# A change to a kernel

A Trainium2 kernel in raw Bass. Each change is traced through the code before it is run; then its result is given, and at the end why.

## The inputs

From the reference program:

~~~python
D_MODEL = 1024
BATCH = 1
SEQ = 512
DEPTH = 2
CHUNK = 64
Q_BLOCK = 128
RMS_EPS = 1e-6
ROPE_BASE = 10000.0
RET_HEADS = 8
RET_QK_DIM = D_MODEL // RET_HEADS
RET_V_DIM = 2 * RET_QK_DIM
RET_QK_WIDTH = RET_HEADS * RET_QK_DIM
RET_WIDTH = RET_HEADS * RET_V_DIM
RET_IN = 2 * RET_QK_WIDTH + 2 * RET_WIDTH
MLA_HEADS = 8
MLA_NOPE = 128
MLA_ROPE = 64
MLA_V = 128
MLA_WIDTH = MLA_HEADS * MLA_V
Q_LORA = 384
KV_LORA = 256
MLA_IN = Q_LORA + MLA_WIDTH
N_A_LAYERS = DEPTH // 2
N_B_LAYERS = DEPTH - N_A_LAYERS
CONV_WIDTH = 3
N_HEADS = 8
HEAD_DIM = D_MODEL // (2 * N_HEADS)
V_HEAD_DIM = 2 * HEAD_DIM
QK_WIDTH = N_HEADS * 2 * HEAD_DIM
V_WIDTH = N_HEADS * V_HEAD_DIM
D_FF = ((8 * D_MODEL // 3 + 127) // 128) * 128
PLE_DIM = 256
N_BUCKETS = 32
MAX_DISTANCE = 128
EPS = 1e-6
_drawn_inputs = setup_inputs
def setup_inputs(seed=0):
    out = dict(first_inputs(seed))
    for name, value in second_inputs(seed + 1).items():
        if name != "x":
            out[name + "_2"] = value
    return out
def setup_inputs(seed=0):
    import zlib
    import numpy as np
    out = dict(_drawn_inputs(seed))
    spreads = {}
    factors = {'g_q_lat': 3.591,
     'g_post_b': 3.555,
     'g_pre_ple_2': 19.901,
     'g_post_mix_2': 3.103,
     'g_post_ffn_2': 3.372,
     'g_post_ple_2': 3.399,
     'g_kv_2': 3.153,
     'g_subln_2': 4.283}
    for name, (base, spread) in spreads.items():
        noise = np.random.default_rng([zlib.crc32(name.encode()), seed]).standard_normal(out[name].shape)
        drawn = base * np.exp(spread * noise) if base else spread * noise
        out[name] = __import__('jax').numpy.asarray(drawn.astype(out[name].dtype))
    for name, factor in factors.items():
        out[name] = (out[name] * factor).astype(out[name].dtype)
    return out
~~~

## The kernel

This version passes the check below. Parts that the changes do not touch are left out, as marked.

~~~python
import math
import numpy as np
import concourse.bass as bass
from concourse import mybir
F32 = mybir.dt.float32
F32R = mybir.dt.float32r
I32 = mybir.dt.int32
ALU = mybir.AluOpType
ACT = mybir.ActivationFunctionType
AXX = mybir.AxisListType.X
P = 128
KD = 8
# ... lines 13 to 40 left out
WIDE = {
# ... lines 42 to 64 left out
    "dif": ("g_post_ple_2", 0, 4096, 0.5),
    "ffn1": ("g_post_mix_2", 8, 1024, 1.0),
    "ple1": ("g_post_ffn_2", 8, 1024, 1.0),
    "end": ("g_post_ple_2", 8, 4096, 0.5),
}
BEFORE = {"lat": "ret", "mix": "lat", "ffn0": "mix", "ple0": "ffn0", "dif": "ple0", "ffn1": "dif", "ple1": "ffn1",
          "end": "ple1"}
INPUTS_FREE = {
    "lat": {0: ("pe", "ret", "o", "h", 7, 1)},
    "mix": {0: ("pe", "lat", "pv", 7)},
    "ffn0": {0: ("pe", "mix", "p", 7, 2)},
    "ple0": {0: ("pe", "ffn0", "up", 21, 1), 6: ("pe", "ple0", "proj", 2)},
    "dif": {0: ("pe", "ffn0", "o", 7)},
    "ffn1": {0: ("pe", "dif", "pv", 7)},
    "ple1": {0: ("pe", "ffn1", "up", 21, 1), 6: ("pe", "ple1", "proj", 2)},
}
SUMS_AT = 5
OUT = {"ret": ("w_out_a", 16), "lat": ("w_out_b", 8), "mix": ("w_sc_out_2", 8), "ffn0": ("w_ffn_down_2_0", NF),
       "dif": ("w_o_2", 8), "ffn1": ("w_ffn_down_2_1", NF)}
SPLIT = {"ret": 1, "lat": 2, "mix": 2, "ffn0": 1, "ple0": 2, "dif": 2, "ffn1": 1, "ple1": 2}
# ... lines 85 to 90 stand in the diff
    "head 7, c": [(3, 0), (3, 1)],
    "head 7, d": [(4, 0), (4, 1)],
    "head 7, e": [(5, 0), (5, 1)],
    "turn": [(k, m) for k in (0, 1) for m in (2, 3)],
    "values": [(k, m) for k in range(2, 6) for m in (2, 3)],
    "gated": [(6, m) for m in range(4)] + [(k, 4) for k in range(7)],
    "last": [(7, m) for m in range(5)],
}
DIF_OUT = {
    "head 7, a": [(0, 0), (1, 0)],
    "head 7, b": [(2, 0), (3, 0)],
    "head 7, c": [(4, 0)],
    "head 7, d": [(5, 0)],
    "turn": [(k, m) for k in range(2) for m in (1, 2, 3)],
    "values": [(k, m) for k in (2, 3, 4) for m in (1, 2, 3)],
    "sums": [(5, 1), (5, 2)],
    "root": [(5, 3)] + [(6, m) for m in range(4)],
    "spread": [(k, 4) for k in range(7)],
    "last": [(7, m) for m in range(5)],
}
def weight_order():
# ... lines 112 to 114 left out
    def wide(sets, K=KD):
        out.extend((name, k, c) for k in range(K) for name, c, _ in sets)
# ... lines 117 to 119 left out
        name, K = OUT[s]
# ... lines 121 to 211 left out
    def tick(self, sem, *events, by=1):
        self.n[sem] = self.n.get(sem, 0) + by
        if self.handles is None:
            for e in events:
                self.value[e] = (sem, self.n[sem])
            return None, by
        return self.handles[sem], by
    def at(self, *event):
        if self.handles is None:
            return None, 1
        sem, n = self.value[event]
        return self.handles[sem], n
# ... lines 224 to 232 left out
class Ring:
    def __init__(self, slots):
        self.slots, self.n = list(slots), 0
    def next(self):
        b = self.slots[self.n % len(self.slots)]
        self.n += 1
        return b
class Net:
# ... lines 241 to 243 left out
        self.tick, self.at = self.c.tick, self.c.at
        self.alloc()
        self.place, self.prior, self.smalls, self.smn, self.nheld = {}, {}, {}, 0, 0
        self.y_tenants = {}
        self.plan()
    def alloc(self):
# ... lines 250 to 270 left out
        self.bank = [Slot(ctx.enter_context(nc.psum_tensor(f"pb{i}", [P, 512], F32))[:, :]) for i in range(8)]
# ... lines 272 to 278 left out
        self.ret_z = fr(D0 + 6656, 16384)
# ... lines 280 to 331 left out
    def seat(self, slot, *key):
        self.place[key], self.prior[key] = slot.ap, slot.tenant
        slot.tenant = key
    def freed(self, *key):
        p = self.prior[key]
        return [] if p is None else [self.at("free", *p)]
    def plan(self):
# ... lines 339 to 349 left out
        self.ring = Ring(self.late_banks)
# ... lines 351 to 365 left out
            for k in range(HALF_STEPS):
                self.seat(tmp.next(), "t", s, "z", k)
        for k in range(1, KD):
            self.seat(tmp.next(), "t", s, "sq", k)
            if s != "ret" and k + 2 < KD:
                self.seat(tmp.next(), "t", s, "z", k + 2)
        self.seat(self.bank[7], "sums", s, "pre")
        self.seat(self.bank[6 if s == "ret" else 7], "spread", s, "pre")
    def plan_out(self, s, ring, between=None):
        for m in range(4):
            self.seat(ring.next(), s, "o", m)
        if between:
            between()
        for m in range(4, 8 - SPLIT[s]):
            self.seat(ring.next(), s, "o", m)
        for p in range(2):
            for m in range(8 - SPLIT[s], 8):
                self.seat(ring.next(), s, "o", m, p)
        for m in range(1, 8):
            self.seat(self.tmp.next(), "t", s, "osq", m)
# ... lines 386 to 392 stand in the diff
                seat(tmp.next(), "t", "ret", x, 0, n)
        for e in range(2):
            seat(tmp.next(), "t", "ret", "g", 0, e)
        for p in range(2):
# ... lines 397 to 407 stand in the diff
            if h < 7:
                for n in range(2):
                    seat(pr.next(), "ret", "qk", h + 1, n)
                    for x in "AB":
                        seat(tmp.next(), "t", "ret", x, h + 1, n)
            for i in range(2):
                seat(bank[5 + i], "ret", "o", "h", h, i)
            if h < 7:
                for p in range(2):
                    seat(pr.next(), "ret", "v", h + 1, p)
                for e in range(2):
                    seat(pr.next(), "ret", "g", h + 1, e)
                    seat(tmp.next(), "t", "ret", "g", h + 1, e)
        self.ring = Ring(bank[0:6])
        self.plan_out("ret", self.ring, lambda: turn(7))
    def plan_lat(self):
        tmp, seat, bank = self.tmp, self.seat, self.bank
        self.plan_entry("lat")
        seat(tmp.next(), "t", "lat", "mask")
        for m in range(2):
# ... lines 428 to 434 left out
        pr = Ring([bank[6]] + [self.ring.next() for _ in range(6)] + [bank[7]])
        for m in range(8):
            seat(pr.next() if m < 6 else bank[13 - m], "lat", "g", m)
            if m == 1:
                seat(pr.next(), "sums", "lat", "kv")
                for i in (1, 2):
                    seat(tmp.next(), "t", "lat", "cqsq", i)
            elif m == 4:
                seat(pr.next(), "spread", "lat", "kv")
                seat(pr.next(), "sums", "lat", "cq")
            seat(tmp.next(), "t", "lat", "tanh", m)
            if m == 5:
                for x in "rqk":
                    seat(pr.next(), "lat", x, 0)
                seat(pr.next(), "spread", "lat", "cq")
                for x in "kABq":
                    seat(tmp.next(), "t", "lat", x, 0)
        pr, srg, ptr = Ring(bank[0:2]), Ring(bank[2:5]), Ring(bank[5:7])
        probs = Ring(self.tmps[0:4])
        tm = Ring(self.tmps[4:6] + [Slot(self.R)])
        def rope(h):
            seat(pr.next(), "lat", "r", h)
            for x in "AB":
                seat(tm.next(), "t", "lat", x, h)
        def head(what, h):
            seat(pr.next(), "lat", what, h)
            seat(tm.next(), "t", "lat", what, h)
        def value(h):
            for p in range(2):
                seat(pr.next(), "lat", "v", h, p)
# ... lines 465 to 467 left out
        def turn(h, i):
            seat(ptr.next(), "lat", "t", h, i)
# ... lines 470 to 502 left out
    def plan_mix(self):
        seat = self.seat
        self.ring = pr = Ring(self.bank[0:6])
        self.plan_entry("mix")
        own, self.tmp = self.tmp, Ring(self.tmps + self.y_slots)
        for m in range(8):
            if m >= 2:
                for i in range(3):
                    seat(self.bank[6] if (m, i) == (2, 0) else pr.next(), "mix", "p", m, i)
# ... lines 512 to 519 left out
        self.plan_out("mix", pr)
    def plan_ffn(self, s, L):
        seat, pr = self.seat, self.ring
        self.plan_entry(s)
        own, self.tmp = self.tmp, Ring(self.tmps + self.y_slots)
# ... lines 525 to 527 left out
        for m in range(NF):
# ... lines 529 to 531 left out
            if m >= 3:
                for i in range(2):
                    seat(self.bank[6] if (m, i) == (3, 0) else pr.next(), s, "up", m, i)
# ... lines 535 to 542 left out
        self.plan_out(s, pr)
    def plan_ple(self, s):
        seat, pr = self.seat, self.ring
        self.plan_norm(s)
        for m in range(3):
            seat(pr.next(), s, "proj", m)
        wide = [pr.slots[(pr.n + n) % 6] for n in range(6)]
# ... lines 550 to 571 left out
    def plan_dif(self):
        seat, bank = self.seat, self.late_banks + self.bank[6:8]
        self.ring = Ring(bank[0:6])
# ... lines 575 to 578 left out
        pr, srg, ptr = Ring(bank[0:2]), Ring(bank[2:5]), Ring(bank[5:7])
        self.extra = [Slot(self.fd(4096, 512)), Slot(self.fd(4608, 512)), Slot(self.R2), Slot(self.acc[:, :])]
        own, self.tmp = self.tmp, Ring(self.tmps + self.extra)
        tmp = self.tmp
        def key(h):
            seat(pr.next(), "dif", "k", h)
            seat(tmp.next(), "t", "dif", "k", h)
        def value(c, p):
            seat(pr.next(), "dif", "v", c, p)
# ... lines 588 to 592 left out
        def turn(h, i):
            seat(ptr.next(), "dif", "t", h, i)
# ... lines 595 to 597 left out
        def sums_of(h):
            seat((srg if h < 7 else pr).next(), "dif", "hs", h)
        def finish(h):
            seat(pr.next(), "dif", "hr", h)
# ... lines 602 to 607 left out
        for h in range(8):
# ... lines 609 to 613 left out
            if h == 7:
                seat(bank[1], "dif", "o", 0)
                pr = Ring(bank[0:1])
# ... lines 617 to 675 left out
    def weights(self, pe, name, k, c, n=128):
        i = BLOCK[name, k, c]
        u = i // UNIT
        if i == 0:
            pe.wait_ge(*self.at("w_lo first"))
        elif u > self.pe_at and i >= 4:
            pe.wait_ge(*self.at("w_lo", u))
            self.pe_at = u
        w = 1024 * (u % RING) + 128 * (i % UNIT)
        return self.WH[:, w:w + n], self.WL[:, w:w + n], u
    def mm(self, pe, out, terms, first=True, last=True):
        n = len(terms)
        for i, (l, r) in enumerate(terms):
            m = pe.matmul(out, l, r, start=first and i == 0, stop=last and i == n - 1)
        return m
    def pe_tile(self, pe, key, name, c, K, xin, ready=None, between=None):
        for w in self.freed(*key):
            pe.wait_ge(*w)
        for k in range(K):
            wh, wl, u = self.weights(pe, name, k, c)
            if ready:
                pe.wait_ge(*self.at(*ready(k)))
            m = self.mm(pe, self.place[key], [(wh, xin(0, k)), (wh, xin(1, k)), (wl, xin(0, k))], k == 0, k == K - 1)
            done = [("pe", *key)] if k == K - 1 else []
# ... lines 700 to 708 stand in the diff
                wh, wl, u = self.weights(pe, name, k, c)
                if n == 0:
                    pe.wait_ge(*self.at(*ready(k)))
                m = self.mm(pe, self.place[keys[n]], [(wh, xin(0, k)), (wh, xin(1, k)), (wl, xin(0, k))], k == 0,
                            k == K - 1)
                done = [("pe", *keys[n])] if k == K - 1 else []
                m.then_inc(*self.tick("pe_proj", ("unit", u), *done))
            if k in between:
                between[k]()
    def pe_natural(self, pe, s, h, name, cs, K, xin, ready=None, halves=range(2), between=None):
        for p in halves:
            for w in self.freed(s, "v", h, p):
                pe.wait_ge(*w)
            for t in (2 * p, 2 * p + 1):
                sl = slice(128 * t, 128 * t + 128)
                out = self.place[s, "v", h, p][:, 256 * (t % 2):256 * (t % 2) + 256]
                for k in range(K):
                    wh, wl, u = self.weights(pe, name, k, cs[0], 256)
                    if ready:
                        pe.wait_ge(*self.at(*ready(k)))
                    m = self.mm(pe, out, [(xin(0, k)[:, sl], wh), (xin(0, k)[:, sl], wl), (xin(1, k)[:, sl], wh)],
                                k == 0, k == K - 1)
                    done = [("pe", s, "v", h, p)] if k == K - 1 and t % 2 else []
                    m.then_inc(*self.tick("pe_proj", ("unit", u), *done))
                if between and t % 2 == 0:
                    between()
# ... lines 735 to 754 left out
    def pe_sums(self, pe, key, ready, more=(), p=None):
        b, chunks, q = self.place["sums", *key], range(4) if p is None else (2 * p, 2 * p + 1), () if p is None else (p,)
        pe.wait_ge(*self.at(*ready))
        for w in self.freed("sums", *key):
            pe.wait_ge(*w)
        for c in chunks:
            sl = slice(128 * c, 128 * c + 128)
            m = pe.matmul(b[:, c:c + 1], self.acc[:, sl], self.ones[:, 0:1], start=True, stop=not more)
            for n, t in enumerate(more):
                if c == chunks[0]:
                    pe.wait_ge(*self.at("osq", *t, *q))
                m = pe.matmul(b[:, c:c + 1], self.place["t", t[0], "osq", t[1]][:, sl], self.ones[:, 0:1],
# ... lines 767 to 791 left out
    def dve_rsqrt(self, dve, key, a, y, done, out_scale=1.0):
# ... lines 793 to 808 left out
        dve.scalar_tensor_tensor(out=y, in0=u, scalar=q[3], in1=y, op0=ALU.add, op1=ALU.mult).then_inc(
            *self.tick("newton", done))
    def pe_half_sums(self, pe, s, p):
        b, first = BEFORE[s], 6 if (s, p) == ("end", 1) else 7
        self.pe_sums(pe, (s, "post", p), ("acc", b, "y", first - 1, p), [(b, m) for m in range(first, 8)], p)
# ... lines 814 to 818 left out
    def dve_scaled(self, dve, s, k, p):
        name, base, _, _ = POST[s]
        t, b = self.place["t", s, "z", k], BEFORE[s]
        key, first = (s, "post", p), 8 - SPLIT[b]
        if k == 0:
            dve.wait_ge(*self.at("spread", *key))
            if p == 0:
                dve.wait_ge(*self.at("y_kept", b, first - 1))
        if k == first and p == 0:
# ... lines 828 to 837 left out
    def dve_added(self, dve, s, k, p=None, made=None):
        q = () if p is None else (p,)
        dve.wait_ge(*self.at("scaled", s, k, *(q or made or ())))
        done = [("x", s, k), ("free", "t", s, "z", k)] if p != 0 else []
        dve.tensor_tensor(part(self.xt(k), p), part(self.xt(k), p), part(self.place["t", s, "z", k], p),
                          ALU.add).then_inc(*self.tick("added", ("x", s, k, *q), *done))
    def act_rounded(self, act, s, k, p=None):
        q = () if p is None else (p,)
        for g, (name, base, at) in enumerate(GAINS[s]):
# ... lines 847 to 866 left out
        for g, (name, base, at) in enumerate(GAINS[s]):
# ... lines 868 to 872 left out
    def pe_entry(self, pe, s):
        sets = [(name, c, self.xin(o)) for name, c, o in WIDE[s]]
        between = {}
        if BEFORE[s] not in OUT:
            between = {(0, 0, 5): lambda: self.pe_half_sums(pe, s, 1), (0, 2, 1): lambda: self.pe_half_spread(pe, s, 1)}
        elif not s.startswith("ple"):
            between = {(0, 0, 1): lambda: self.pe_half_sums(pe, s, 1), (0, 1, 2): lambda: self.pe_half_spread(pe, s, 1)}
        for p in range(2):
            for k in range(HALF_STEPS):
                for n, (name, c, xin) in enumerate(sets):
# ... lines 883 to 890 left out
                    self.mm(pe, part(self.place[key], p), [(wh, xh), (wh, xl), (wl, xh)], k == 0 and p == 0,
                            False).then_inc(*self.tick("pe_proj", ("unit", u)))
                    if (p, k, n) in between:
                        between[p, k, n]()
        self.pe_wide(pe, s, sets, [(s, "w", n) for n in range(len(sets))], KD, lambda k: ("xg", s, k),
                     {KD - 2: lambda: self.pe_sums(pe, (s, "pre"), ("acc", s, "x", 7)),
                      KD - 1: lambda: self.pe_spread(pe, (s, "pre"))}, HALF_STEPS)
    def dve_entry(self, dve, s, more, first=None, late=None):
# ... lines 899 to 908 left out
        for p in range(2):
            if p:
                self.dve_norm(dve, s, 1)
                if first:
                    self.lo_to(dve, first)
# ... lines 914 to 949 left out
    def act_entry(self, act, s, more, first=None, between=None, spare=None, late=None):
# ... lines 951 to 966 left out
        if first:
            self.hi_to(act, first)
        else:
            lead(0)
        if between:
            between()
        self.act_rounded(act, s, 0, 1)
        self.act_rounded(act, s, 1, 1)
        lead(0)
        self.act_square(act, s, 0)
        self.act_rounded(act, s, 2, 1)
        lead(1)
        self.act_square(act, s, 1)
        self.act_square(act, s, 2)
        for k in range(HALF_STEPS, KD):
            self.act_rounded(act, s, k)
            self.act_square(act, s, k)
            lead(k - 1)
        lead(KD - 1)
        self.hi_to(act, more)
# ... lines 987 to 995 stand in the diff
        after = [t for t in BEFORE if BEFORE[t] == s][0]
        halved = range(8 - SPLIT[s], 8)
        for m in range(first, halved[0]):
            self.pe_tile(pe, (s, "o", m), name, m, K, xin)
        for p in range(2):
            for m in halved:
                key = (s, "o", m, p)
                for w in self.freed(*key):
                    pe.wait_ge(*w)
                for k in range(K):
                    wh, wl, u = self.weights(pe, name, k, m)
                    xh, xl = part(xin(0, k), p), part(xin(1, k), p)
                    i = self.mm(pe, part(self.place[key], p), [(wh, xh), (wh, xl), (wl, xh)], k == 0, k == K - 1)
                    done = ([("pe", *key)] if k == K - 1 else []) + ([("pe", s, "o", 7)] if (p, m, k) == (1, 7, K - 1)
                                                                     else [])
                    i.then_inc(*self.tick("pe_proj", ("unit", u), *done))
                    if p and m == halved[0] and k == 1:
                        self.pe_half_sums(pe, after, 0)
                    if p and K * (m - halved[0]) + k == 8:
                        self.pe_half_spread(pe, after, 0)
    def pe_out_steps(self, pe, s, steps, xin, ready):
        name, K = OUT[s]
        for k, m in steps:
            key = (s, "o", m)
            if k == 0:
                for w in self.freed(*key):
                    pe.wait_ge(*w)
            wh, wl, u = self.weights(pe, name, k, m)
            pe.wait_ge(*self.at(*ready(k)))
            i = self.mm(pe, self.place[key], [(wh, xin(0, k)), (wh, xin(1, k)), (wl, xin(0, k))], k == 0, k == K - 1)
            done = [("pe", *key)] if k == K - 1 else []
            i.then_inc(*self.tick("pe_proj", ("unit", u), *done))
    def act_out(self, act, s, between, waits):
        name, K = OUT[s]
        for k in range(K):
            self.hi_to(act, BLOCK[name, k, 3])
            if k in between:
                between[k]()
        self.act_kept(act, s, waits)
    def act_kept(self, act, s, waits):
        name, K = OUT[s]
# ... lines 1037 to 1058 left out
        name, K = OUT[s]
        return BLOCK[name, K - 1, 6] if K == KD else BLOCK[name, K - 1 - UNIT, 7]
    def dve_out(self, dve, s, between):
        name, K = OUT[s]
        for k in range(K):
            self.lo_to(dve, BLOCK[name, k, 3])
            if k in between:
                between[k]()
        self.lo_to(dve, self.out_lead(s))
    def pool_out(self, pool, s):
        for m in range(1, 7):
            halved = s in SPLIT and m >= 8 - SPLIT[s]
            for p in (range(1 if (s, m) == ("ple1", 6) else 2) if halved else (None,)):
                pool.wait_ge(*self.at("osq", s, m, *(() if p is None else (p,))))
                pool.wait_ge(*self.at("acc", s, "y", m - 1))
                done = [("acc", s, "y", m)] if p is None else []
                done += [("acc", s, "y", m, x) for x in range(2) if p in (None, x)]
                done += [("free", "t", s, "osq", m)] if p != 0 else []
                acc = part(self.acc[:, :], p)
                pool.tensor_tensor(acc, acc, part(self.place["t", s, "osq", m], p), ALU.add).then_inc(
                    *self.tick("acc", *done))
    def load_out(self, sp, s):
        name, K = OUT[s]
        self.load_to(sp, BLOCK[name, K - 1, 7])
    def dve_rope(self, dve, t, key, bank, tab, tabw):
        A, B = self.place["t", t, "A", *key], self.place["t", t, "B", *key]
# ... lines 1085 to 1095 left out
    def pool_rope(self, pool, t, key):
        A, B = self.place["t", t, "A", *key], self.place["t", t, "B", *key]
# ... lines 1098 to 1100 left out
    def dve_tables(self, dve, tab, loaded, r, done, R=None):
# ... lines 1102 to 1105 left out
        dve.tensor_tensor(tab[:, 512:1024], tab[:, 512:1024], R, ALU.mult).then_inc(
            *self.tick("tables_scaled", done))
    def dve_gate(self, dve, s, key, bank, g, r, reuse=None, later=False):
# ... lines 1109 to 1111 left out
            dve.wait_ge(*self.at(*reuse))
        dve.tensor_tensor(g, self.place[bank], self.R, ALU.mult).then_inc(
            *self.tick("gate_in", ("gate_in", s, *key), ("free", *bank)))
        if not later:
            self.dve_gate_out(dve, s, key, g)
    def dve_gate_out(self, dve, s, key, g):
        t = ("t", s, "tanh", *key) if s == "lat" else ("t", s, "g", *key)
        dve.wait_ge(*self.at("tanh", s, *key))
        dve.scalar_tensor_tensor(out=g, in0=self.place[t], scalar=1.0, in1=g, op0=ALU.add, op1=ALU.mult).then_inc(
            *self.tick("gate", ("gate", s, *key), ("free", *t)))
    def act_gate(self, act, s, key, g):
        t = ("t", s, "tanh", *key) if s == "lat" else ("t", s, "g", *key)
        act.wait_ge(*self.at("gate_in", s, *key))
        for w in self.freed(*t):
            act.wait_ge(*w)
        act.activation(self.place[t], g, ACT.Tanh, scale=0.5).then_inc(*self.tick("tanh", ("tanh", s, *key)))
    def ret_vdst(self, t):
        V = self.ret_v
        return V[:, 256 * t:256 * t + 256], V[:, 1024 + 256 * t:1280 + 256 * t]
    def ret_gate_of(self, h, e):
# ... lines 1132 to 1137 stand in the diff
            self.pe_natural(pe, "ret", h, "w_in_a", (16 + 2 * h, 17 + 2 * h), KD, xin)
        def scores(h):
# ... lines 1140 to 1149 stand in the diff
            S, V = self.ret_s, self.ret_v
            pe.wait_ge(*self.at("v", "ret", h, 1))
            for i in range(4):
                key = ("ret", "o", "h", h, i // 2)
                if i % 2 == 0:
                    for w in self.freed(*key):
                        pe.wait_ge(*w)
                terms = []
                for j in range(i + 1):
                    o = OFFS[j] + 128 * (i - j)
                    sh, sl = S[:, o:o + 128], S[:, 1280 + o:1280 + o + 128]
                    vh, vl = V[:, 256 * j:256 * j + 256], V[:, 1024 + 256 * j:1280 + 256 * j]
                    terms += [(sh, vh), (sl, vh), (sh, vl)]
                pe.wait_ge(*self.at("ret_s", h, i))
                m = self.mm(pe, self.place[key][:, 256 * (i % 2):256 * (i % 2) + 256], terms)
                if i % 2:
                    m.then_inc(*self.tick("pe_values", ("pe", *key)))
        def turn(h):
            pe.wait_ge(*self.at("on", h))
            for e in range(2):
                key = ("ret", "t", h, e)
                for w in self.freed(*key):
                    pe.wait_ge(*w)
                for i in range(4):
                    m = pe.transpose(self.place[key][:, 128 * i:128 * i + 128],
                                     self.ret_on[:, 256 * i + 128 * e:256 * i + 128 * e + 128], self.ident[:, :])
                m.then_inc(*self.tick("pe_turn", ("pe", *key)))
        self.pe_wide(pe, "ret", [(name, c, xin) for name, c, _ in WIDE["ret"]], [("ret", "w", n) for n in range(4)], KD,
                     lambda k: ("xg", "ret", k),
                     {SUMS_AT + 1: lambda: self.pe_sums(pe, ("ret", "pre"), ("acc", "ret", "x", 7)),
                      KD - 1: lambda: self.pe_spread(pe, ("ret", "pre"))})
        values_in(0)
        for h in range(8):
            scores(h)
            if h:
                turn(h - 1)
# ... lines 1186 to 1197 stand in the diff
            act.wait_ge(*self.at("rope", "ret", h, n))
            if h:
                act.wait_ge(*self.at("pe", "ret", "s", h - 1, 3))
            act.activation(qk[2 * n], self.place["t", "ret", "A", h, n], ACT.Copy).then_inc(
                *self.tick("qk_hi", ("qk_hi", h, n)))
        def values_in(h):
            self.hi_to(act, BLOCK["w_in_a", KD - 1, 17 + 2 * h])
            self.act_natural(act, "ret", h, self.ret_vdst, ("ret", "pre"),
                             ("pe", "ret", "o", "h", h - 1, 1) if h else None)
        def scores(h):
            for j in range(4):
                n, o = 512 - 128 * j, OFFS[j]
                act.wait_ge(*self.at("masked", h, j))
                if h:
                    act.wait_ge(*self.at("pe", "ret", "o", "h", h - 1, 1))
                act.activation(S[:, o:o + n], self.place["t", "ret", "s", h, j][:, 0:n], ACT.Copy).then_inc(
                    *self.tick("s_hi", ("s_hi", h, j)))
        def turn(h):
            for e in range(2):
                k = 2 * h + e
                act.wait_ge(*self.at("gated", k))
                act.activation(Z[:, 512 * k:512 * k + 512], self.place["t", "ret", "t", h, e], ACT.Copy).then_inc(
                    *self.tick("z_hi", ("z_hi", "ret", k)))
# ... lines 1221 to 1242 left out
        self.act_out(act, "ret", {2: lambda: turn(7)}, [("pe", "ret", "t", 7, 1), ("ret_z", 15)])
    def hi_entry_ret(self, act):
        xin = self.xin(0)
# ... lines 1246 to 1253 left out
        act.wait_ge(*self.at("load first"))
        act.activation(hi[:, 0:512], src[:, 0:512], ACT.Copy).then_inc(*self.tick("w_hi", ("w_hi first",)))
# ... lines 1256 to 1261 left out
            if k % 2:
                self.hi_to(act, UNIT * ((k + 1) // 2 - AHEAD))
            if k - 1 == SUMS_AT + 1:
                self.act_square(act, "ret", k)
        self.hi_to(act, BLOCK["w_in_a", KD - 1, 33])
        self.act_spread(act, ("ret", "pre"), self.R)
    def dve_ret(self, dve):
        S, Z = self.ret_s, self.ret_z
        xin = self.xin(0)
        def qk_out(h, n):
            bank = ("ret", "qk", h, n) if h else ("ret", "w", n)
            self.dve_rope(dve, "ret", (h, n), bank, self.ret_tab, ("tables", "ret"))
        def gate(h, e, later=False):
            bank = ("ret", "g", h, e) if h else ("ret", "w", 2 + e)
            self.dve_gate(dve, "ret", (h, e), bank, self.ret_gate_of(h, e), ("r", "ret", "pre"), None, later)
        def values_in(h):
            self.lo_to(dve, BLOCK["w_in_a", KD - 1, 17 + 2 * h])
            self.dve_natural(dve, "ret", h, self.ret_vdst, ("ret", "pre"))
        def scores(h):
            d = self.ret_dec[h % 2]
            for j in range(4):
                n = 512 - 128 * j
                t = ("t", "ret", "s", h, j)
                dve.wait_ge(*self.at("pe", "ret", "s", h, j))
# ... lines 1286 to 1293 stand in the diff
                key = ("ret", "o", "h", h, i // 2)
                s6 = self.small(("s6", h, i), 6)
                dve.wait_ge(*self.at("pe", *key))
                dve.bn_stats(s6, self.place[key][:, 256 * (i % 2):256 * (i % 2) + 256]).then_inc(
                    *self.tick("bn", ("bn_stats", h, i)))
                dve.wait_ge(*self.at("bn_stats", h, i))
                dve.bn_aggr(mv[:, 2 * i:2 * i + 2], s6).then_inc(*self.tick("bn", ("bn", h, i)))
            var, rs = self.small(("var", h), 4), self.small(("rs", h), 4)
            dve.wait_ge(*self.at("bn", h, 3))
            dve.tensor_scalar(var, mv.rearrange("p (i t) -> p i t", t=2)[:, :, 1], EPS, None, ALU.add).then_inc(
                *self.tick("bn", ("var", h)))
            dve.wait_ge(*self.at("var", h))
            self.dve_rsqrt(dve, ("ret", "o", h), var, rs, ("rs", h))
            dve.wait_ge(*self.at("rs", h))
            if h:
                dve.wait_ge(*self.at("pe", "ret", "t", h - 1, 1))
            for i in range(4):
                key = ("ret", "o", "h", h, i // 2)
                m = dve.tensor_scalar(self.ret_on[:, 256 * i:256 * i + 256],
                                      self.place[key][:, 256 * (i % 2):256 * (i % 2) + 256], mv[:, 2 * i:2 * i + 1],
# ... lines 1314 to 1316 left out
        def turn(h):
            for e in range(2):
                k, key = 2 * h + e, ("ret", "t", h, e)
                dve.wait_ge(*self.at("pe", *key))
                dve.wait_ge(*self.at("gate", "ret", h, e))
                if k == 0:
                    dve.wait_ge(*self.at("half_gain"))
                for w in self.freed("t", *key):
                    dve.wait_ge(*w)
                dve.scalar_tensor_tensor(out=self.place["t", "ret", "t", h, e], in0=self.place[key],
                                         scalar=self.gn[:, k:k + 1], in1=self.ret_gate_of(h, e), op0=ALU.mult,
                                         op1=ALU.mult).then_inc(*self.tick("gated", ("gated", k), ("free", *key)))
# ... lines 1329 to 1334 left out
        dve.wait_ge(*self.at("w_hi first"))
        dve.tensor_tensor(lo[:, 0:512], src[:, 0:512], hi[:, 0:512].bitcast(F32), ALU.subtract).then_inc(
            *self.tick("w_lo", ("w_lo first",)))
# ... lines 1338 to 1378 left out
    def pool_ret(self, pool):
        qk, S, Z = self.ret_qk, self.ret_s, self.ret_z
# ... lines 1381 to 1392 left out
        def turn(h):
            for e in range(2):
                k = 2 * h + e
                pool.wait_ge(*self.at("z_hi", "ret", k))
                pool.tensor_tensor(Z[:, 8192 + 512 * k:8704 + 512 * k], self.place["t", "ret", "t", h, e],
                                   Z[:, 512 * k:512 * k + 512].bitcast(F32), ALU.subtract).then_inc(
                    *self.tick("z_lo", ("ret_z", k), ("free", "t", "ret", "t", h, e)))
# ... lines 1400 to 1410 left out
    def sp_ret(self, sp):
        sp.dma_start(self.ret_tab, self.ins["rope_a"][:, :]).then_inc(*self.tick("tables_in", ("tab_in", "ret"), by=16))
        def decay(h):
            if h >= 2:
                sp.wait_ge(*self.at("masked", h - 2, 3))
# ... lines 1416 to 1437 left out
    def lat_pt_of(self, i):
        sl = slice(128 * i, 128 * i + 128)
        return [self.lat_pt[:, 2048 * p:2048 * p + 2048].rearrange("p (j c) -> p j c", c=512)[:, 0:i + 1, sl]
# ... lines 1441 to 1444 left out
    def pe_lat(self, pe):
# ... lines 1446 to 1454 left out
        def scores(h, i):
# ... lines 1456 to 1461 left out
            sl = slice(128 * i, 128 * i + 128)
            qh, ql = q[:, sl], q[:, 512 + 128 * i:640 + 128 * i]
            rh, rl = qq[:, sl], qq[:, 512 + 128 * i:640 + 128 * i]
# ... lines 1465 to 1468 left out
            self.mm(pe, b[:, 0:n], [(rh, th), (rh, tl), (rl, th), (qh, kh), (qh, kl)], True, False)
            self.mm(pe, b[:, n - 128:n], [(self.MK[:, 0:128], self.MK[:, 128:256])], False, False)
            self.mm(pe, b[:, 0:n], [(ql, kh)], False, True).then_inc(*self.tick("pe_scores", ("pe", "lat", "s", h, i)))
        def turn(h, i):
            t, b = ("t", "lat", "s", h, i), self.lat_turned(h, i)
            pe.wait_ge(*self.at("probs", h, i))
            if i != 1:
                for w in self.freed("lat", "t", h, max(i, 1)):
                    pe.wait_ge(*w)
            for j in range(i + 1):
                sl = slice(128 * j, 128 * j + 128)
                m = pe.transpose(b[:, sl], self.place[t][:, sl], self.ident[:, :])
            m.then_inc(*self.tick("pe_turn", ("pe", "lat", "t", h, i), ("free", *t)))
        def values(h):
# ... lines 1483 to 1488 left out
            for j in range(4):
# ... lines 1490 to 1492 left out
                m = self.mm(pe, b[:, 128 * j:512], [(vh, ph), (vl, ph), (vh, pl)], j == 0, j == 3)
            m.then_inc(*self.tick("pe_values", ("pe", "lat", "pv", h)))
        def out(group):
            self.pe_out_steps(pe, "lat", LAT_OUT[group], self.lat_zin, lambda k: ("lat_z", k))
# ... lines 1497 to 1595 left out
        def turn(h, i):
            act.wait_ge(*self.at("pe", "lat", "t", h, max(i, 1)))
            if h:
                act.wait_ge(*self.at("pe", "lat", "pv", h - 1))
            act.activation(self.lat_pt_of(i)[0], self.lat_blocks(h, i), ACT.Copy).then_inc(
                *self.tick("pt_hi", ("pt_hi", "lat", h, i)))
# ... lines 1602 to 1699 left out
    def dve_lat(self, dve):
        tab = self.lat_tab
        def scaled(name, m, src, hi, lo, what, *done):
            dve.wait_ge(*self.at("lat_hi", what, m))
            dve.scalar_tensor_tensor(out=lo, in0=src, scalar=self.col(name, m), in1=hi.bitcast(F32), op0=ALU.mult,
                                     op1=ALU.subtract).then_inc(*self.tick("lat_lo", *done))
# ... lines 1706 to 1746 left out
        def turn(h, i):
            hi, lo = self.lat_pt_of(i)
            dve.wait_ge(*self.at("pt_hi", "lat", h, max(i, 1)))
            dve.tensor_tensor(lo, self.lat_blocks(h, i), hi.bitcast(F32), ALU.subtract).then_inc(
                *self.tick("pt_lo", ("pt", h, i), *([("free", "lat", "t", h, i)] if i else [])))
# ... lines 1752 to 1772 left out
        for par in range(2):
            o = 1024 * par
            hi, lo = self.lat_kr[:, o:o + 512], self.lat_kr[:, o + 512:o + 1024]
            done = [("kr", par)] + ([("free", "t", "lat", "A", "kr")] if par else [])
            dve.wait_ge(*self.at("lat_hi", "kr", par))
            dve.scalar_tensor_tensor(out=lo, in0=self.place["t", "lat", "A", "kr"], scalar=self.masks[:, par:par + 1],
                                     in1=hi.bitcast(F32), op0=ALU.mult, op1=ALU.subtract).then_inc(
                *self.tick("lat_lo", *done))
# ... lines 1781 to 1904 left out
    def act_tap(self, act, u, o, w, after, done):
# ... lines 1906 to 1908 left out
        act.activation(self.place[o], self.place[u], ACT.Copy, scale=w).then_inc(*self.tick("tap", done))
    def dve_taps(self, dve, u, o, w, after, done):
        u, o = self.place[u], self.place[o]
        dve.wait_ge(*self.at(*after))
        dve.scalar_tensor_tensor(out=o[:, 1:512], in0=u[:, 0:511], scalar=w[1], in1=o[:, 1:512], op0=ALU.mult,
                                 op1=ALU.add).then_inc(*self.tick("taps", (*done[0], "one")))
        dve.wait_ge(*self.at(*done[0], "one"))
        dve.scalar_tensor_tensor(out=o[:, 2:512], in0=u[:, 0:510], scalar=w[0], in1=o[:, 2:512], op0=ALU.mult,
                                 op1=ALU.add).then_inc(*self.tick("taps", *done))
    def pe_mix(self, pe):
        xin = self.xin(D0 + 8192)
# ... lines 1920 to 1935 left out
        self.pe_out(pe, "mix", self.mix_in, lambda k: ("mix_e", k), {})
# ... lines 1937 to 2010 left out
    def sp_mix(self, sp):
# ... lines 2012 to 2016 left out
        for m in range(8):
            if m >= 2:
                self.load_to(sp, BLOCK["w_sc_in_2", KD - 1, m])
            for n in self.mix_rows(m):
                for i in range(2):
                    sp.wait_ge(*self.at("bias_row", i))
                    done = (), (("bias_out", i), ("free", "t", "mix", "bias", i))
                    sp.dma_start(bass.AP(scr.tensor, 16 * n * (TW + 1) + 320 * i,
                                         [[P * (TW + 1), 8], [TW + 1, 16], [1, 320]]),
                                 self.place["t", "mix", "bias", i][0:8, 0:320].unsqueeze(1).broadcast_to([8, 16, 320])
                                 ).then_inc(*self.tick(f"bias_out{i}", *done[n == 7], by=16))
# ... lines 2028 to 2037 left out
    def pe_ffn(self, pe, s, L):
# ... lines 2039 to 2042 left out
        self.pe_out(pe, s, lambda p, k: self.ffn_in(s, p, k), lambda k: ("ffn_m", s, k), {})
    def act_ffn(self, act, s, L):
        down, at = OUT[s][0], self.p_at(f"ple{L}")[0]
# ... lines 2046 to 2075 left out
        down, at = OUT[s][0], self.p_at(f"ple{L}")[0]
# ... lines 2077 to 2137 left out
    def pe_ple(self, pe, s, L):
        name, after = f"w_ple_proj_2_{L}", "dif" if L == 0 else "end"
        def project(m):
            at = self.p_at(s)[0 if m < 3 else 3]
            ready = None
            if m == 0:
                ready = lambda k: ("p", L, k)
            elif m == 3:
                ready = lambda k: ("p_copy", L, 1)
            self.pe_tile(pe, (s, "proj", m), name, m, 2, lambda q, k: self.fr(at[q] + 512 * k, 512), ready)
        def halved(what, m, p, xin, K, between=None):
# ... lines 2149 to 2151 left out
            for k in range(K):
                wh, wl, u = self.weights(pe, f"w_ple_{what}_2_{L}", k, m)
                xh, xl = part(xin(0, k), p), part(xin(1, k), p)
                i = self.mm(pe, part(self.place[key], p), [(wh, xh), (wh, xl), (wl, xh)], k == 0, k == K - 1)
                i.then_inc(*self.tick("pe_proj", ("unit", u), *([("pe", *key)] if k == K - 1 else [])))
                if between and k in between:
                    between[k]()
        def gate(m, p, between=None):
            halved("gate", m, p, self.xin(XAT[s]), KD, between)
# ... lines 2161 to 2239 left out
    def ple_product(self, dve, s, m, p=None):
# ... lines 2241 to 2243 left out
        if m < 3:
            b = self.kept[m]
            dve.wait_ge(*self.at("kept", s, m))
            done = [("kept_read", s, m)]
        else:
            b = self.place[s, "proj", m, *q]
            dve.wait_ge(*self.at("pe", s, "proj", m, *q))
            done = [("free", s, "proj", m, *q)]
        if m < 6:
            done.append(("free", *t))
        dve.scalar_tensor_tensor(out=part(self.Y[m], p), in0=part(self.place[t], p), scalar=1.0, in1=part(b, p),
                                 op0=ALU.add, op1=ALU.mult).then_inc(
            *self.tick("y_kept_dve", ("y_kept", s, m), ("y_kept", s, m, *q), *done))
# ... lines 2257 to 2293 left out
    def dif_pt_of(self, i):
        sl = slice(128 * i, 128 * i + 128)
        return [self.dif_pt[:, 2048 * p:2048 * p + 2048].rearrange("p (j c) -> p j c", c=512)[:, 0:i + 1, sl]
# ... lines 2297 to 2302 left out
    def pe_dif(self, pe):
        QZ, pt, xin = self.dif_qz, self.dif_pt, self.xin(XAT["dif"])
# ... lines 2305 to 2308 left out
        def value(c, halves, between=None):
            self.pe_natural(pe, "dif", c, "w_kv_2", (8 + 2 * c, 9 + 2 * c), KD, self.dif_xkv, None, halves, between)
        def scores(h, i):
# ... lines 2312 to 2318 left out
            for a, b in ((0, 0), (0, 1), (1, 0)):
                for p in range(2):
                    hs, o = slice(64 * p, 64 * p + 64), 1024 * h + 512 * a + 128 * i
# ... lines 2322 to 2325 left out
        def turn(h, i):
            b = self.dif_turned(h, i)
            pe.wait_ge(*self.at("probs", "dif", h, i))
            if i != 1:
                for w in self.freed("dif", "t", h, max(i, 1)):
                    pe.wait_ge(*w)
            for j in range(i + 1):
                sl = slice(128 * j, 128 * j + 128)
                m = pe.transpose(b[:, sl], self.dif_s(h, i, 0)[:, sl], self.ident[:, :])
            m.then_inc(*self.tick("pe_turn", ("pe", "dif", "t", h, i), ("free", *self.dif_row(h, i, 0))))
        def values(h):
# ... lines 2337 to 2341 left out
            for j in range(4):
# ... lines 2343 to 2345 left out
                m = self.mm(pe, b[:, 128 * j:512], [(vh, ph), (vh, pl), (vl, ph)], j == 0, j == 3)
# ... lines 2347 to 2365 left out
        def out(group):
            self.pe_out_steps(pe, "dif", DIF_OUT[group], self.dif_zin, lambda k: ("dif_z", k))
        def query(m):
            for k in range(KD):
# ... lines 2370 to 2373 left out
                i = self.mm(pe, self.place["dif", "q", m], [(wh, xin(0, k)), (wh, xin(1, k)), (wl, xin(0, k))], k == 0,
                            k == KD - 1)
                done = [("pe", "dif", "q", m)] if k == KD - 1 else []
                i.then_inc(*self.tick("pe_proj", ("unit", u), *done))
# ... lines 2378 to 2451 left out
        def turn(h, i):
            act.wait_ge(*self.at("pe", "dif", "t", h, max(i, 1)))
            if h:
                act.wait_ge(*self.at("pe", "dif", "pv", h - 1))
            act.activation(self.dif_pt_of(i)[0], self.dif_blocks(h, i), ACT.Copy).then_inc(
                *self.tick("pt_hi", ("pt_hi", "dif", h, i)))
# ... lines 2458 to 2527 left out
    def dve_dif(self, dve):
# ... lines 2529 to 2569 left out
        def combine(h, a):
            w, pair = self.small(("dw", h), 4), slice(a, a + 2)
# ... lines 2572 to 2580 left out
            for i in (a, a + 1):
                t0, t1 = [self.dif_s(h, i, p) for p in range(2)]
                done = [("free", *self.dif_row(h, i, 1))] if i >= 2 else []
                dve.scalar_tensor_tensor(out=t0, in0=t1, scalar=w[:, i:i + 1], in1=t0, op0=ALU.mult,
                                         op1=ALU.add).then_inc(*self.tick("probs", ("probs", "dif", h, i), *done))
        def turn(h, i):
            hi, lo = self.dif_pt_of(i)
            dve.wait_ge(*self.at("pt_hi", "dif", h, max(i, 1)))
            dve.tensor_tensor(lo, self.dif_blocks(h, i), hi.bitcast(F32), ALU.subtract).then_inc(
                *self.tick("pt_lo", ("dif_pt", h, i), *([("free", "dif", "t", h, i)] if i else [])))
# ... lines 2591 to 2769 left out
    def load_piece(self, sp, i):
        sl = slice(512 * i, 512 * i + 512)
        sp.dma_start(self.stage[:, sl], self.ins["ws"][0:P, sl]).then_inc(
            *self.tick("load0" if i else "load_first", ("load", 0) if i else ("load first",), by=16))
# ... lines 2774 to 2839 left out
        for p, K in ((0, 5), (1, 4)):
# ... lines 2841 to 2919 left out
def lay_out(inputs):
# ... lines 2921 to 2930 left out
    for i, block in enumerate(ORDER):
        if block is None:
            continue
# ... lines 2934 to 2938 left out
    for n, at in COLS.items():
# ... lines 2940 to 2955 left out
    shapes.update(ws=(NUNITS * 128, 128 * UNIT), cols=(128, NCOL), xT=(1024, 512), pT=(512, 512), rb=(33, 8),
                  lam=(1, 256))
# ... lines 2958 to 2966 left out
~~~

## The check

Each version is built for the chip and then run in the instruction-level simulator with its race detector on. The run must end, and the outputs must be finite and agree with the reference within bounds. A version can fail by a data race, a semaphore race, a deadlock, NaN or inf, wrong values, a read of memory that it has not written, or a refusal by the build. The simulator fills memory that was never written with NaN and refuses most reads of bytes that still belong to an earlier tile.

## Change 1, to the kernel above

~~~diff
--- before.py
+++ after.py
@@ -85,6 +85,7 @@
 HALF_STEPS = 3
 def part(ap, p):
     return ap if p is None else ap[:, 256 * p:256 * p + 256]
+RET_OUT = [(0, 0), (0, 1)]
 LAT_OUT = {
     "head 7, a": [(k, m) for k in (0, 1) for m in (0, 1)],
     "head 7, b": [(2, 0), (2, 1)],
@@ -386,7 +387,7 @@
     def plan_ret(self):
         self.tmp = Ring(self.tmps)
         tmp, seat, bank = self.tmp, self.seat, self.bank
-        pr, sr = Ring(bank[0:3]), Ring(bank[3:5])
+        pr, sr = Ring(bank[0:3]), Ring(bank[3:5] + [bank[7]])
         self.plan_entry("ret")
         for n in range(2):
             for x in "AB":
@@ -397,11 +398,12 @@
             seat(pr.next(), "ret", "v", 0, p)
         def turn(h):
             for e in range(2):
-                seat(bank[7] if e == 0 else pr.next() if h < 7 else bank[4], "ret", "t", h, e)
+                seat((pr if e else sr).next() if h < 7 else bank[7 - 3 * e], "ret", "t", h, e)
                 seat(tmp.next(), "t", "ret", "t", h, e)
         for h in range(8):
             for j in range(4):
-                seat(sr.next(), "ret", "s", h, j)
+                if j < 3:
+                    seat(sr.next(), "ret", "s", h, j)
                 seat(tmp.next(), "t", "ret", "s", h, j)
             if h:
                 turn(h - 1)
@@ -700,9 +702,11 @@
             m.then_inc(*self.tick("pe_proj", ("unit", u), *done))
             if between and k in between:
                 between[k]()
-    def pe_wide(self, pe, s, sets, keys, K, ready, between, first=0):
+    def pe_wide(self, pe, s, sets, keys, K, ready, between, first=0, taken=()):
         for k in range(first, K):
             for n, (name, c, xin) in enumerate(sets):
+                if (k, n) in taken:
+                    continue
                 if k == 0:
                     for w in self.freed(*keys[n]):
                         pe.wait_ge(*w)
@@ -987,9 +991,10 @@
         if spare:
             spare()
         self.act_spread(act, (s, "pre"), self.R)
-    def pe_out(self, pe, s, xin, ready, between):
+    def pe_out(self, pe, s, xin, ready, between, taken=()):
         name, K = OUT[s]
-        self.pe_wide(pe, s, [(name, m, xin) for m in range(4)], [(s, "o", m) for m in range(4)], K, ready, between)
+        self.pe_wide(pe, s, [(name, m, xin) for m in range(4)], [(s, "o", m) for m in range(4)], K, ready, between,
+                     taken=taken)
         self.pe_out_end(pe, s, 4, xin)
     def pe_out_end(self, pe, s, first, xin):
         name, K = OUT[s]
@@ -1132,6 +1137,9 @@
         return self.ret_gate[2 * (h % 2) + e]
     def ret_zin(self, p, k):
         return self.ret_z[:, 8192 * p + 512 * k:8192 * p + 512 * k + 512]
+    def ret_s_bank(self, h, j):
+        o = 256 if j == 3 else 0
+        return self.place["ret", "s", h, min(j, 2)][:, o:o + 512 - 128 * j]
     def pe_ret(self, pe):
         xin = self.xin(0)
         def values_in(h):
@@ -1140,10 +1148,11 @@
             qh, ql, kh, kl = self.ret_qk
             pe.wait_ge(*self.at("qk", h, 1))
             for j in range(4):
-                n, sl = 512 - 128 * j, slice(128 * j, 128 * j + 128)
-                for w in self.freed("ret", "s", h, j):
-                    pe.wait_ge(*w)
-                self.mm(pe, self.place["ret", "s", h, j][:, 0:n],
+                sl = slice(128 * j, 128 * j + 128)
+                if j < 3:
+                    for w in self.freed("ret", "s", h, j):
+                        pe.wait_ge(*w)
+                self.mm(pe, self.ret_s_bank(h, j),
                         [(kh[:, sl], qh[:, 128 * j:512]), (kh[:, sl], ql[:, 128 * j:512]),
                          (kl[:, sl], qh[:, 128 * j:512])]).then_inc(*self.tick("pe_scores", ("pe", "ret", "s", h, j)))
         def values(h):
@@ -1186,12 +1195,14 @@
             if h < 7:
                 for n in range(2):
                     self.pe_tile(pe, ("ret", "qk", h + 1, n), "w_in_a", h + 1 + 8 * n, KD, xin)
+            else:
+                self.pe_out_steps(pe, "ret", RET_OUT, self.ret_zin, lambda k: ("ret_z", k))
             values(h)
             if h < 7:
                 values_in(h + 1)
                 for e in range(2):
                     self.pe_tile(pe, ("ret", "g", h + 1, e), "w_in_a", 32 + 2 * (h + 1) + e, KD, xin)
-        self.pe_out(pe, "ret", self.ret_zin, lambda k: ("ret_z", k), {2: lambda: turn(7)})
+        self.pe_out(pe, "ret", self.ret_zin, lambda k: ("ret_z", k), {2: lambda: turn(7)}, RET_OUT)
     def act_ret(self, act):
         qk, S, Z = self.ret_qk, self.ret_s, self.ret_z
         def qk_out(h, n):
@@ -1286,8 +1297,9 @@
                 dve.wait_ge(*self.at("decay", h))
                 for w in self.freed(*t):
                     dve.wait_ge(*w)
-                dve.tensor_tensor(self.place[t][:, 0:n], self.place["ret", "s", h, j][:, 0:n], d[:, 0:n],
-                                  ALU.mult).then_inc(*self.tick("masked", ("masked", h, j), ("free", "ret", "s", h, j)))
+                done = [] if j == 2 else [("free", "ret", "s", h, min(j, 2))]
+                dve.tensor_tensor(self.place[t][:, 0:n], self.ret_s_bank(h, j), d[:, 0:n], ALU.mult).then_inc(
+                    *self.tick("masked", ("masked", h, j), *done))
         def norm(h):
             mv = self.small(("mv", h), 8)
             for i in range(4):
~~~

### Trace

1. The hunks, in the diff's order.
- `RET_OUT = [(0, 0), (0, 1)]`: a new list of (k, m) steps.
- `plan_ret`: `sr` grows from banks 3, 4 to 3, 4, 7.
- `plan_ret`'s `turn`: e=0 takes `sr`, e=1 takes `pr`. For h=7 they take `bank[7]` and `bank[4]`. Score tile j=3 no longer has a seat in PSUM.
- `pe_wide` and `pe_out`: `taken` skips steps.
- `ret_s_bank`: j=3 uses columns 256:384 of the bank of (h, 2).
- PE `scores`: j=3 has no `freed` wait and writes into bank (h, 2).
- `pe_ret`: at h=7, the two out steps run before `values(7)`, and `pe_out` gets `RET_OUT`.
- DVE `scores`: it reads through `ret_s_bank`. The free event of (h, 2) moves to the j=3 instruction.

2. Slots of `sr`. Head 0 takes indices 0, 1, 2, which are banks 3, 4, 7. Head 1 takes 3, 4, 5, again banks 3, 4, 7, and `turn(0)` e=0 takes index 6, bank 3. Head 2 takes 7, 8, 9, which are banks 4, 7, 3, then `turn(1)` takes 10, bank 4. Head 7 starts at 3 + 4·6 = 27, so banks 3, 4, 7, and `turn(6)` e=0 takes 30, bank 3. Could a tenant be seated with no free event? s(h, 0) and s(h, 1) are freed by `done` at j=0 and j=1. s(h, 2) is freed at j=3, because `min(3, 2)` is 2. Every `t` tile is freed by `("free", *key)` in the DVE turn. The first tenant of bank 7 has `("sums", "ret", "pre")` as prior, as the old t(0, 0) did. The names close.

3. Slots of `pr`. The two v tiles of head 0 take indices 0, 1. Head 0 then uses six more, and heads 1 to 6 use 1+2+2+2 = 7 each, so 50 are used before head 7. `turn(6)` e=1 takes index 50, bank 2. g(7, 0) was index 48, bank 0, and g(7, 1) was 49, bank 1. The out ring puts o0 on bank 0 and o1 on bank 1, with those gate tiles as priors. Are they free before `values(7)`? They are freed at `gate_in`, which needs the gate projection of head 7, issued by PE in head 6's trip. DVE's place for that gate is in left-out lines.

4. Do the early out steps read the right bytes? `ret_z` 0 comes from pool's `turn(0)`, which belongs to head 1's trip, long before. The weights (0, 0), (0, 1) of `w_out_a` are the first two of a k-major order, and head 7 consumes no other weight before them, so the consuming order is unchanged. `start` is set at k=0 in `pe_out_steps`. The later `pe_wide` skips (0, 0) and (0, 1) and continues k=1 without `start` in banks 0 and 1. `values(7)` writes banks 5 and 6 in between, so no `first_mm` touches the open groups. The sum is whole.

5. Could the early steps hang? PE now waits for `w_lo` of the first `w_out_a` unit before `values(7)`, and DVE's `norm(7)` waits for `values(7)`. If DVE rounded that unit only after `norm(7)`, the engines would wait for each other. The relevant part of `dve_ret` is left out, so this stays open and counts little.

6. `turn(7)`: e=0 on bank 7 has prior s(7, 2), freed at masked (7, 3), and e=1 on bank 4 has prior s(7, 1). o2 is on bank 2 after t(6, 1), and o3 on bank 3 after t(6, 0). Both are freed by DVE's turn(6). Nothing is lost there.

7. The shared bank. j=2 has n = 256 and fills columns 0:256; j=3 has n = 128 and fills 256:384. The columns are disjoint and within 512. The j=3 group starts with `start=True`, which clears bits of the whole bank but no data. The Trainium skill's page on PSUM says so, and the j=2 group is already complete. Values therefore survive.

8. Can DVE read columns 0:256 while PE writes 256:384? PE issues j=2 with `then_inc(*self.tick("pe_scores", ("pe", "ret", "s", h, j)))`, then goes straight to j=3, whose `freed` wait is gone with `if j < 3`. With four ticks a head, and if `pe_scores` is ticked only here in this stage, head 0's j=2 completes at 3 and j=3 at 4. DVE's read of j=2 is preceded by `dve.wait_ge(*self.at("pe", "ret", "s", h, j))` with j=2, so it starts at count 3. PE's three matmuls of j=3 may then be running in bank 7, over all 128 partitions.

9. Does another wait supply that order? Before the j=2 multiply DVE also waits for the decay DMA and for the free of its SBUF tile's prior tenant. Those events belong to the table load and to earlier tiles. None follows PE's j=3 matmul. In the other direction PE's j=3 waits for nothing after j=2. A middle trip repeats it: at h=2 the bank is 3, and the waited count is again that of j=2, one below j=3. The last head does the same in bank 7.

10. Does disjointness of columns excuse it? The PSUM page says that a TensorE write and a VectorE read in one bank and one 32-partition quadrant at the same time collide whatever the addresses, and that guarding must be by bank. Elsewhere this kernel guards shared banks exactly so: `turn` in `act_lat` waits for `max(i, 1)` because tiles 0 and 1 share a bank, and `values` in `pe_ret` ticks only at odd i. Here the DVE wait for j=2 was left at j, not moved to 3. The pair is unordered in every head.

11. Speed may hide the overlap: DVE has two longer multiplies before j=2, and PE usually finishes j=3 first. That is a matter of timing, not of order; a detector that looks for ordering reports it, one that looks only for actual overlap might not.

12. Weighing. Bank seats, accumulation groups and the early out steps hold on the printed lines; the hang of step 5 rests on unseen lines. The fault that rests on printed lines is the DVE read of score tile 2 against the PE write of score tile 3 in one PSUM bank, first in head 0 on bank 7. The forecast is a PSUM bank conflict reported as a data race.

Verdict before the run: it fails with a data race (chance of passing: 14 in 100).

### Result

The version failed with a data race.

~~~text
PsumBankConflict: PSUM bank conflict (core 0): DVE READ(pb7) and the earlier PE WRITE(pb7) both use PSUM bank 7, partitions 0-31, and nothing orders them: the earlier instruction is PE instruction #224 and engine DVE is only synchronized with PE instructions through #221.
Prior Instruction I-9725 :  PE Matmult out=[dt.float32@pb7_set+256:[[512, 128], [1, 128]]] in=[dt.float32r@FR_set+8576:[[31232, 128], [1, 128]], dt.float32r@FR_set+10112:[[31232, 128], [1, 128]]] start_tensor_calc=False stop_tensor_calc=True tile_size=(128, 128) tile_position=(0, 0)  update:S[s_pe_scores]++1
Current Instruction I-4191 : DVE TensorTensor wait:S[s_qk_lo]>=2 out=[dt.float32@T_set+1536:[[3072, 128], [1, 256]]] in=[dt.float32@pb7_set:[[512, 128], [1, 256]], dt.float32@FD_set+1024:[[5120, 128], [1, 256]]] op=AluOpType.mult  update:S[s_masked]++1
~~~

## Trying a fix

Steps 8 to 10 found this: DVE is synchronized with PE through #221, the last matmul of score tile 2, while #224 is tile 3's third, writing pb7+256. DVE's tile 2 wait must count tile 3, since both share the bank. No other printed wait shows the slip.

~~~diff
--- before.py
+++ after.py
@@ -1294,5 +1294,5 @@
                 n = 512 - 128 * j
                 t = ("t", "ret", "s", h, j)
-                dve.wait_ge(*self.at("pe", "ret", "s", h, j))
+                dve.wait_ge(*self.at("pe", "ret", "s", h, 3 if j == 2 else j))
                 dve.wait_ge(*self.at("decay", h))
                 for w in self.freed(*t):
~~~

The wait for tile 2 now follows PE's last write to the shared bank in every head. PE needs nothing from DVE between tiles 2 and 3, so no cycle arises, and the bank's free event still comes after both reads. Semaphore counts and space are unchanged. The remaining risk is that the race hid a hang at the early out steps, whose w_out_a rounding order lies in left-out lines; that weighs moderately. Chance of passing: 83 in 100.

The patched version passed the check.

The run confirms the raised wait: the check passes, though the patched version was not run on a chip. The patch cures the fault. It gives up only the overlap of DVE's tile 2 multiply with PE's tile 3 matmuls; the shared bank and the early out steps stay. The risk named in the forecast, a hang hidden in left-out lines, did not appear. The printed lines show no other place to mend.

## Why change 1 failed

The Trainium skill's page on PSUM supplies the rule: a TensorE write and a VectorE read in one bank and quadrant must be ordered, whatever the address. On a chip an overlap would raise `PSUM_COLLISION` and mostly give the reader wrong data; whether the two overlap there depends on timing, since nothing orders them. Before the change each score tile had its own seat, on banks 3 and 4 alternately, so tile 3 never shared tile 2's bank.

The trace in hindsight. Step 8 decided the case, step 9 ruled out another ordering wait, and step 10 applied the bank rule. The forecast pair, head 0 on bank 7, is the printed one.

Step 5 rested on left-out `dve_ret` lines, step 4's weight order on left-out `weight_order` lines, and step 8's counts on an assumption about `pe_scores`. The patched version keeps the early out steps and the `sr` seats and passes, so step 5's hang does not occur in the simulator. Step 11's doubt is settled: the checker reports missing order.

To carry over. When two separately signalled matmul groups are packed into one PSUM bank, check that each access by another engine is ordered against each group that uses the same 32-partition quadrant: either the reader waits for the last group written there, or the later group waits for the read. Disjoint columns do not replace that order.
